# A change to a kernel

A Trainium2 kernel in raw Bass. Each change is traced through the code before it is run; then its result is given, and at the end why.

## The inputs

From the reference program:

~~~python
D_MODEL = 1024
BATCH = 1
SEQ = 256
DEPTH = 2
GRID_W = 64
CTX_LEN = 256
RWKV_HEADS = 8
RWKV_HEAD_DIM = 64
RWKV_WIDTH = RWKV_HEADS * RWKV_HEAD_DIM
DECAY_LORA = 64
AAA_LORA = 64
GATE_LORA = 128
N_DIR = 2
GN_EPS = 64e-5
MLA_HEADS = 8
QK_NOPE = 64
QK_ROPE = 32
QK_HEAD = QK_NOPE + QK_ROPE
V_HEAD = 64
MLA_WIDTH = MLA_HEADS * V_HEAD
Q_LORA = 384
KV_LORA = 128
ROPE_AXIS = QK_ROPE // 2
ROPE_THETA = 10000.0
Q_BLOCK = 128
FNO_GROUPS = 8
FNO_GROUP_DIM = 64
FNO_WIDTH = FNO_GROUPS * FNO_GROUP_DIM
N_BRANCH = 3
N_RWKV_IN = 3 * RWKV_WIDTH + N_DIR * DECAY_LORA + N_DIR * AAA_LORA + GATE_LORA
N_MLA_IN = Q_LORA + KV_LORA + QK_ROPE
N_IN = N_RWKV_IN + N_MLA_IN + FNO_WIDTH + N_BRANCH * D_MODEL
IN_SPLITS = (N_RWKV_IN, N_RWKV_IN + N_MLA_IN, N_RWKV_IN + N_MLA_IN + FNO_WIDTH)
FFN_HIDDEN = ((8 * D_MODEL + 3 * 256 - 1) // (3 * 256)) * 256
RMS_EPS = 1e-6
kernel_name = "hybrid_rwkv7_mla_fnet_dit_block"
~~~

The reference program's inputs, by name, type and shape:

~~~text
x: float32 [1, 256, 1024]
c: float32 [1, 1024]
ctx: float32 [1, 256, 1024]
c_ctx: float32 [1024]
w_mod: float32 [2, 1024, 6144]
b_mod: float32 [2, 6144]
g_norm1: float32 [2, 1024]
w_in: float32 [2, 1024, 6048]
mu_prev: float32 [2, 1920]
mu_next: float32 [2, 1920]
w0: float32 [2, 2, 512]
w2: float32 [2, 2, 64, 512]
a0: float32 [2, 2, 512]
a2: float32 [2, 2, 64, 512]
k_k: float32 [2, 512]
k_a: float32 [2, 512]
r_k: float32 [2, 8, 64]
g2: float32 [2, 128, 512]
gn_w: float32 [2, 512]
gn_b: float32 [2, 512]
w_rwkv_o: float32 [2, 512, 1024]
g_cq: float32 [2, 384]
g_ckv: float32 [2, 128]
w_uq: float32 [2, 384, 768]
w_ukv: float32 [2, 128, 1024]
g_qn: float32 [2, 96]
g_kn: float32 [2, 96]
w_mla_o: float32 [2, 512, 1024]
w_fno: float32 [2, 512, 1024]
w_out: float32 [2, 1024, 1024]
g_norm2: float32 [2, 1024]
w_ffn_in: float32 [2, 1024, 5632]
w_ffn_out: float32 [2, 2816, 1024]
~~~

## The kernel

This version passes the check below. Parts that the changes do not touch are left out, as marked.

~~~python
from contextlib import ExitStack
import concourse.bass as bass
import numpy as np
from concourse import mybir
FP32 = mybir.dt.float32
FP32R = mybir.dt.float32r
ACT = mybir.ActivationFunctionType
ALU = mybir.AluOpType
AX = mybir.AxisListType
P = 128
D = 1024
DT = D // P
SEQ = 256
CTX = 256
TOK = CTX + SEQ
DEPTH = 2
GRID_W = 64
HEADS = 8
HD = 64
PAIRS = HEADS // 2
WIDTH = HEADS * HD
NDIR = 2
Z_R, Z_K, Z_V, Z_W, Z_A, Z_G = 0, 4, 8, 12, 13, 14
Z_TILES = 15
# ... lines 25 to 33 left out
C_GATE = C_FNO + WIDTH
# ... lines 35 to 47 left out
VEC_ROWS = [("g_norm1", 8), ("g_norm2", 8), ("mu_prev", 15), ("mu_next", 15), ("w0", 8), ("a0", 8),
            ("k_k", 4), ("k_a", 4), ("r_k", 4), ("gn_w", 4), ("gn_b", 4), ("g_cq", 3), ("g_ckv", 1)]
# ... lines 50 to 56 left out
def shape_constants():
# ... lines 58 to 79 left out
    for axis, pos in enumerate((t // GRID_W, t % GRID_W)):
# ... lines 81 to 93 left out
        earlier = (lambda a, b: a < b) if d == 0 else (lambda a, b: a > b)
# ... lines 95 to 115 left out
    def mark(self, ins):
        self.made += Signal.trips
        return ins.then_inc(self.sem, 1)
# ... lines 119 to 131 left out
def build_in(ctx, nc, ins, out, debug):
    def sb(name, shape):
        return ctx.enter_context(nc.sbuf_tensor(name, shape, FP32))
    def sig(name):
        return Signal(ctx, nc, name)
# ... lines 137 to 155 left out
    ka_rest = sb("ka_rest", [P, PAIRS])
    g_head = sb("g_head", [QK, 2])
    w2_sb = sb("w2_sb", [P, WIDTH])
    a2_sb = sb("a2_sb", [P, WIDTH])
    g2_sb = sb("g2_sb", [P, WIDTH])
    DEC = [sb(f"decay_{d}", [HD, HEADS]) for d in range(NDIR)]
    DEC_KEPT = [sb(f"decay_kept_{d}", [HD, HEADS]) for d in range(NDIR)]
    BANK = ctx.enter_context(nc.psum_tensor("BANK", [P, 8, 512], FP32))
    arena = (nc.sbuf_base + 63) // 64 * 64
    arena_n = (nc.sbuf_usable_end - arena) // 64 * 16
    def place(name, at, n, dtype=FP32):
        return nc.alloc_sbuf_tensor_at(name, [P, n], dtype, offset=arena + 4 * at)[:]
    def parts(name, at, tiles, n=TOK):
        return [place(f"{name}_{x}", at + i * tiles * n, tiles * n, FP32R).rearrange("p (k t) -> p k t", t=n)
                for i, x in enumerate(("high", "low"))]
    WORK0 = SLOTS * SLOT
    RING = place("RING", 0, SLOTS * SLOT).rearrange("p (s n) -> p s n", s=SLOTS)
# ... lines 173 to 175 left out
    WORK = place("WORK", WORK0, WORK_N)
    HS = parts("H", H0, DT)
    WS2 = parts("W", W0, CHUNKS, CHUNK_W)
    def carve(mem, at, *shape):
        n = 1
        for s in shape:
            n *= s
        flat = mem[:, at:at + n]
        if len(shape) == 1:
            return flat
        names = "abcd"[:len(shape)]
        return flat.rearrange(f"p ({' '.join(names)}) -> p {' '.join(names)}",
                              **{k: s for k, s in zip(names[1:], shape[1:])})
    def v(name, i):
        at = VEC_AT[name][0] + i
        return vec[:, at:at + 1]
# ... lines 192 to 225 left out
    class Chunks:
# ... lines 227 to 234 left out
        def issue(self, sp, ahead=None):
            last = {load: c for c, (load, *_) in enumerate(self.chunks)}
            self.loads.issue(sp, lambda i: low_ready(last[i] + 1 - self.early) if last[i] >= self.early else None, ahead)
# ... lines 238 to 243 left out
        def make_high(self, act, c):
            self.loads.arrived(act, self.chunks[c][0])
            high_ready.mark(nc.scalar.activation(self.part(0, c), self.raw(c), ACT.Copy))
        def make_low(self, c):
            low_ready.mark(nc.vector.tensor_tensor(self.part(1, c), self.raw(c), self.part(0, c).bitcast(FP32), ALU.subtract))
# ... lines 249 to 253 left out
        def low(self, dve, c):
            if self.early <= c < len(self.chunks):
                dve.wait_ge(*high_ready(c + 1 - self.early))
                self.make_low(c)
        def arrived(self, pe, c):
            if c >= self.early:
                pe.wait_ge(*low_ready(c + 1 - self.early))
            return self.part(0, c), self.part(1, c)
        def high_ahead(self, act, before=None):
# ... lines 263 to 267 left out
        def low_ahead(self, dve, before=None):
            done = len(before.chunks) - before.early if before else 0
            for c in range(CHUNKS):
                dve.wait_ge(*high_ready(done + c + 1))
# ... lines 272 to 283 left out
    pe_sig, act_sig, dve_sig, pool_sig = sig("pe_step"), sig("act_step"), sig("dve_step"), sig("pool_step")
# ... lines 285 to 290 left out
    h_ready = sig("h_ready")
    product = sig("product")
    evacuated = sig("evacuated")
# ... lines 294 to 296 left out
    high_ready = sig("weights_high")
    low_ready = sig("weights_low")
# ... lines 299 to 308 left out
    tokens_in = carve(WORK, 0, 4, D)
    c_rows = carve(WORK, 4 * D, P)[0:2 * DT]
# ... lines 311 to 361 left out
    def modulation(l, w, ahead):
        mod_rows = carve(WORK, 0, 4, 4 * P)
        n0 = rows_loaded["n"]
        rows_loaded["n"] += len(VEC_ROWS) + 1
        with stage() as block:
# ... lines 367 to 370 left out
            def _(pool):
# ... lines 372 to 378 left out
                pool.dma_start(w2_sb[:], ins["w2"][l].rearrange("d r c -> (d r) c")).then_inc(small_in, 16)
                pool.dma_start(a2_sb[:], ins["a2"][l].rearrange("d r c -> (d r) c")).then_inc(small_in, 16)
# ... lines 381 to 385 left out
            def _(pe):
                for g in range(GROUPS + 1):
                    if g < GROUPS:
                        if g >= 4:
                            pe.wait_ge(*evacuated(g - 3))
# ... lines 391 to 396 left out
                    if g >= 1:
                        pe.wait_ge(*evacuated(g))
# ... lines 399 to 407 left out
            def _(act):
                for c in range(CHUNKS):
                    w.high(act, c)
                for g in range(GROUPS):
# ... lines 412 to 416 left out
                    evacuated.mark(nc.scalar.activation(mod_rows[0:2, g % 4], BANK[0:2, 4 + g % 4], ACT.Copy))
            @block.vector
            def _(dve):
# ... lines 420 to 427 left out
                dve_sig.mark(nc.vector.tensor_tensor(mu_self[:], vec[:, mp:mp + Z_TILES], vec[:, mn:mn + Z_TILES], ALU.add))
                ka = VEC_AT["k_a"][0]
                dve_sig.mark(nc.vector.tensor_scalar(ka_rest[:], vec[:, ka:ka + PAIRS], -1.0, 1.0, ALU.mult, ALU.add))
                dve.wait_ge(*dve_sig(4))
                nc.vector.tensor_scalar(mu_self[:], mu_self[:], -1.0, 1.0, ALU.mult, ALU.add)
                dve.wait_ge(*turned_out(GROUPS))
                flat = mod[:].rearrange("p q k s -> p (q k) s")
                dve_sig.mark(nc.vector.tensor_tensor(flat, BANK[:, 2, 0:2 * N_BMOD].rearrange("p (m s) -> p m s", s=2),
                                                     bmod[:].unsqueeze(2).to_broadcast([P, N_BMOD, 2]), ALU.add))
                dve.wait_ge(*dve_sig(5))
                for which, dst, g in ((1, scale_1, "g_norm1"), (4, scale_2, "g_norm2")):
                    at = VEC_AT[g][0]
                    dve_sig.mark(nc.vector.tensor_scalar(dst[:], mod[:, which], 1.0, None, ALU.add))
# ... lines 441 to 443 left out
    def norm(scale, shift, t0, ahead, save=False):
        n = TOK - t0
        sq = carve(WORK, 0, DT, TOK)
        rms = carve(WORK, DT * TOK, TOK)
        segs = [s for s in range(2) if s * CTX >= t0]
        cells = [(k, s) for k in range(DT) for s in segs]
        with stage() as block:
            @block.scalar
            def _(act):
# ... lines 453 to 457 left out
                for i, (k, s) in enumerate(cells):
# ... lines 459 to 468 left out
            def _(dve):
                dve.wait_ge(*sums(1))
                dve_sig.mark(nc.vector.tensor_scalar(rms[:, t0:], BANK[:, 0, 0:n], 1.0 / D, RMS_EPS, ALU.mult, ALU.add))
# ... lines 472 to 476 left out
                for i in range(len(cells) + LAG):
# ... lines 478 to 482 left out
                    if i >= LAG:
# ... lines 484 to 486 left out
                        h_ready.mark(nc.vector.scalar_tensor_tensor(HS[1][:, k, a:b], sq[:, k, a:b], shift[:, k, s:s + 1],
                                                                    HS[0][:, k, a:b].bitcast(FP32), ALU.add, ALU.subtract))
            @block.sync
            def _(sp):
                if save:
                    sp.wait_ge(*h_ready(len(cells)))
# ... lines 493 to 496 left out
    Z = carve(WORK, 0, Z_TILES, TOK)
    def rwkv_weights(l):
        return Chunks([k_tiles(ins["w_in"][l], c, min(c + 2 * P, N_RWKV_IN)) for c in range(0, N_RWKV_IN, 2 * P)],
                      [(m // 2, 0, DT, (m % 2) * P, P) for m in range(Z_TILES)], lambda c: product(c + 1))
    def project_rwkv(l, w):
        with stage() as block:
# ... lines 503 to 507 left out
            def _(pe):
                for m in range(Z_TILES):
                    wm = w.arrived(pe, m)
                    if m >= 4:
                        pe.wait_ge(*evacuated(m - 3))
                    for k in range(DT):
                        last = product3(BANK[:, m % 4], [x[:, k] for x in wm], [x[:, k] for x in HS], k == 0, k == DT - 1)
                    product.mark(last)
            @block.scalar
            def _(act):
                for c in range(CHUNKS):
                    w.high(act, c)
                for m in range(Z_TILES):
                    act.wait_ge(*product(m + 1))
                    first_cut.mark(nc.scalar.activation(Z[:, m], BANK[:, m % 4], ACT.Copy, scale=mu_self[:, m:m + 1]))
                    w.high(act, m + CHUNKS)
            @block.vector
            def _(dve):
                for c in range(CHUNKS):
                    w.low(dve, c)
                for m in range(Z_TILES):
                    z = Z[:, m].rearrange("p (s t) -> p s t", s=2)
                    raw = BANK[:, m % 4].rearrange("p (s t) -> p s t", s=2)
                    dve.wait_ge(*first_cut(m + 1))
                    dve_sig.mark(nc.vector.scalar_tensor_tensor(z[:, :, 1:], raw[:, :, :SEQ - 1], v("mu_prev", m), z[:, :, 1:],
                                                                ALU.mult, ALU.add))
                    dve.wait_ge(*dve_sig(m + 1))
                    evacuated.mark(nc.vector.scalar_tensor_tensor(z[:, :, :SEQ - 1], raw[:, :, 1:], v("mu_next", m),
                                                                  z[:, :, :SEQ - 1], ALU.mult, ALU.add))
                    w.low(dve, m + CHUNKS)
        Signal.end_stage()
    F0 = Z_TILES * TOK
    KK = carve(WORK, F0, PAIRS, TOK)
    KD = [carve(WORK, F0 + (1 + d) * WIDTH * 4, PAIRS, TOK) for d in range(NDIR)]
    BB = [carve(WORK, F0 + (3 + d) * WIDTH * 4, PAIRS, TOK) for d in range(NDIR)]
    INCL = [carve(WORK, F0 + (5 + d) * WIDTH * 4, PAIRS, TOK) for d in range(NDIR)]
    EXCL = [carve(WORK, F0 + (7 + d) * WIDTH * 4, PAIRS, TOK) for d in range(NDIR)]
    WORK_USED = F0 + 9 * WIDTH * 4
    Y = carve(WORK, Z_K * TOK, PAIRS, TOK)
    r_flat = RING.rearrange("p s n -> p (s n)")
    def features():
# ... lines 549 to 563 stand in the diff
                for j in range(PAIRS):
                    act.wait_ge(*scaled(j + 1))
                    squares.mark(nc.scalar.activation(sqk[:, j], KK[:, j], ACT.Square))
                act.wait_ge(*sums(1))
                first_cut.mark(nc.scalar.activation(head_rows, BANK[0:HEADS, 4], ACT.Sqrt))
                n = 0
                for out, bias in ((EXCL, "w0"), (BB, "a0")):
                    for j in range(PAIRS):
                        for d in range(NDIR):
                            n += 1
                            act.wait_ge(*product(n))
                            gate_ready.mark(nc.scalar.activation(out[d][:, j], BANK[:, n % 4], ACT.Sigmoid, bias=v(bias, d * PAIRS + j)))
                act_sig.mark(nc.scalar.activation(Z[:, Z_G], Z[:, Z_G], ACT.Sigmoid))
            @block.tensor
            def _(pe):
                for j in range(PAIRS):
                    pe.wait_ge(*squares(j + 1))
# ... lines 581 to 587 stand in the diff
                            if n == 1:
# ... lines 589 to 597 stand in the diff
            @block.vector
# ... lines 599 to 604 stand in the diff
                inverse_rms.mark(nc.vector.reciprocal(head_rows, head_rows))
                dve.wait_ge(*pool_sig(2))
                c = 1
                for d in range(NDIR):
                    for j in range(PAIRS):
                        dve.wait_ge(*gate_ready(NDIR * j + d + 1))
                        c += 1
                        dve_sig.mark(nc.vector.tensor_tensor_scan(INCL[d][:, j], chunk_start, EXCL[d][:, j], 0.0, ALU.mult, ALU.add))
                    dve.wait_ge(*dve_sig(c))
                    nc.vector.tensor_tensor(EXCL[d], INCL[d], EXCL[d], ALU.subtract)
                for j in range(PAIRS):
# ... lines 616 to 632 stand in the diff
    def scratch(*shape):
        n = 1
        for s in shape:
            n *= s
        for i, (mem, at, end) in enumerate(free):
            if at + n <= end:
                free[i] = (mem, at + n, end)
                return carve(mem, at, *shape)
        raise ValueError(f"no room for {shape}: {[(a, e) for _, a, e in free]}")
    QR = [scratch(PAIRS, 2, HD) for _ in range(NDIR)]
    BK = [scratch(2, PAIRS, HD) for _ in range(NDIR)]
    VF = [scratch(PAIRS, HD) for _ in range(NDIR)]
    T2 = [scratch(2, PAIRS, HD) for _ in range(NDIR)]
    QRG = [scratch(HEADS, 2, HD) for _ in range(NDIR)]
    STATE_V = [scratch(HEADS, HD) for _ in range(NDIR)]
    SA_V = [scratch(HEADS, HD) for _ in range(NDIR)]
    BK_TOK = [scratch(HEADS, HD) for _ in range(NDIR)]
    ARB = [scratch(HEADS, HD) for _ in range(NDIR)]
    SD = [scratch(HEADS, HD) for _ in range(NDIR)]
    EXPO = scratch(2, PAIRS, HD)
    EXPS = [scratch(3, PAIRS, HD) for _ in range(NDIR)]
    LTS = [scratch(PAIRS, HD) for _ in range(NDIR)]
    LM = [scratch(PAIRS, HD) for _ in range(NDIR)]
    X1 = [scratch(PAIRS, HD) for _ in range(NDIR)]
    WS = [scratch(PAIRS, HD) for _ in range(NDIR)]
    UP, DOWN = slice(0, HD), slice(HD, P)
    s_expo = sig("exponents_ready")
    s_exp = sig("exps_ready")
    s_exp_used = [sig(f"exps_used_{i}") for i in range(2)]
    s_qr = [sig(f"qr_ready_{d}") for d in range(NDIR)]
    s_ops = [sig(f"operands_ready_{d}") for d in range(NDIR)]
    s_qr2 = [sig(f"qr_kept_{d}") for d in range(NDIR)]
    s_gram = [sig(f"gram_{d}") for d in range(NDIR)]
    s_lts = [sig(f"lt_kept_{d}") for d in range(NDIR)]
    s_gram_out = [sig(f"gram_out_{d}") for d in range(NDIR)]
    s_bk_tok = [sig(f"bk_token_major_{d}") for d in range(NDIR)]
    s_v = [sig(f"values_kept_{d}") for d in range(NDIR)]
    s_v_tok = [sig(f"v_token_major_{d}") for d in range(NDIR)]
    s_lm = [sig(f"level_mask_{d}") for d in range(NDIR)]
    s_x1 = [sig(f"x1_product_{d}") for d in range(NDIR)]
    s_x1_out = [sig(f"x1_out_{d}") for d in range(NDIR)]
    s_tx = [sig(f"merge_product_{d}") for d in range(NDIR)]
    s_t = [sig(f"inverse_merged_{d}") for d in range(NDIR)]
    s_w = [sig(f"w_product_{d}") for d in range(NDIR)]
    s_w_out = [sig(f"w_out_{d}") for d in range(NDIR)]
    s_sa_v = [sig(f"values_doubled_{d}") for d in range(NDIR)]
    s_sa = [sig(f"sa_product_{d}") for d in range(NDIR)]
    s_sa_out = [sig(f"sa_out_{d}") for d in range(NDIR)]
    s_y = [sig(f"y_product_{d}") for d in range(NDIR)]
    s_add = [sig(f"state_product_decayed_{d}") for d in range(NDIR)]
    s_ds = [sig(f"state_product_{d}") for d in range(NDIR)]
    s_y_out = [sig(f"y_added_{d}") for d in range(NDIR)]
# ... lines 685 to 690 stand in the diff
    with stage() as block:
        @block.sync
        def _(sp):
            for s in scan_signals:
                sp.sem_inc(s.sem, 1)
                s.made += 1
    Signal.end_stage()
    NL = LEVELS - 1
    N = SEG_CHUNKS
    def lanes(mask):
        return mask.unsqueeze(1).to_broadcast([P, PAIRS, HD])
    STEPS = 2 * N
    def chunk_of(d, i):
        return CHUNK * i if d == 0 else (CHUNK * (N - 1) + (TOK - CHUNK) * i) % TOK
    def scan(context_y):
        y0 = 0 if context_y else N
        def tokens(eng, d, i):
            t = chunk_of(d, i)
            return t if isinstance(i, int) else eng.snap(t, min_val=0, max_val=TOK - CHUNK)
        def run(eng, step):
            for first, end, need_y in ((0, N, context_y), (N, STEPS - 1, True)):
                Signal.trips = end - first
                with eng.Fori(first, end) as i:
                    step(i, need_y, True)
                Signal.trips = 1
            step(STEPS - 1, True, False)
        def level_mask(d, l):
            return masks[:, d, 1 + l]
        def at_step(s, i, k=1, n=0):
            return s.sem, s.base + k * i + n
        first_half = lambda d: slice(HD // 2 * d, HD // 2 * (d + 1))
        later_half = lambda d: first_half(1 - d)
        def of_head(h, half):
            return slice(h * HD + half.start, h * HD + half.stop)
        B_L, B_LT, B_G, B_S = 0, 1, 2, 3
        by_head = lambda tile, h: (tile.rearrange("p (j h) t -> p j h t", h=2)[:, :, h] if len(tile.shape) == 3 else
                                   tile.rearrange("p (j h) q t -> p j h q t", h=2)[:, :, h])
        pairs = lambda bank, a: BANK[:, bank, a:a + HALF].rearrange("p (j t) -> p j t", j=PAIRS)
        with stage() as block:
            @block.gpsimd
            def _(pool):
                def operands(i, t, d):
                    pool.wait_ge(*at_step(s_gram[d], i, 3))
                    pool.wait_ge(*at_step(s_bk_tok[d], i))
                    pool.wait_ge(*at_step(s_exp, i, 2, d + 1))
                    hold(pool, "pool")
                    s_ops[d].mark(nc.gpsimd.tensor_tensor(BK[d][:, 1], KD[d][:, :, bass.ds(t, CHUNK)], EXPS[d][:, 2], ALU.mult))
                def step(i, need_y, more):
                    t = [tokens(pool, d, i + 1) for d in range(NDIR)] if more else None
                    for d in range(NDIR):
                        pool.wait_ge(*at_step(s_st[d], i))
                        pool.wait_ge(*at_step(s_exp, i, 2, d + 1))
                        hold(pool, "pool")
                        nc.gpsimd.tensor_copy(DEC_KEPT[d][:], DEC[d][:])
                        s_sd[d].mark(nc.gpsimd.tensor_tensor(SD[d][UP], STATE_V[d][UP], DEC[d][:].unsqueeze(2).to_broadcast([HD, HEADS, HD]), ALU.mult))
                    for l in range(1, LEVELS):
                        for d in range(NDIR):
                            if l == 1:
                                pool.wait_ge(*at_step(s_lts[d], i, 1, 1))
                            pool.wait_ge(*at_step(s_x1[d], i, NL, l - 1))
                            s_lm[d].mark(nc.gpsimd.tensor_tensor(LM[d], LTS[d], lanes(level_mask(d, l)), ALU.mult))
                        if more and l in (3, 5):
                            d = (l - 3) // 2
                            operands(i + 1, t[d], d)
# ... lines 755 to 760 stand in the diff
                def exps(i, t, d):
                    if d == 1:
                        act.wait_ge(*at_step(s_expo, i, 1, 1))
                    act.wait_ge(*at_step(s_ops[d], i))
                    act.wait_ge(*at_step(s_qr[d], i))
                    at = bass.ds(t, CHUNK)
                    e = EXPS[d]
                    excl = EXCL[0][:, :, at] if d == 0 else EXPO[:, 1]
                    incl = INCL[0][:, :, at] if d == 0 else EXPO[:, 0]
                    nc.scalar.activation(e[:, 0], excl, ACT.Exp, scale=-KAPPA)
                    nc.scalar.activation(e[:, 1], incl, ACT.Exp, scale=-KAPPA)
                    nc.scalar.activation(e[:, 2], incl, ACT.Exp, scale=KAPPA)
                    act.wait_ge(*at_step(s_sd[d], i))
                    for h, rows in enumerate((UP, DOWN)):
                        last = nc.scalar.activation(DEC[d][:].rearrange("p (j h) -> p j h", h=2)[:, :, h:h + 1],
                                                    INCL[d][rows, :, bass.ds(t + (CHUNK - 1), 1)], ACT.Exp, scale=-KAPPA)
                    s_exp.mark(last)
                def step(i, need_y, more):
                    here = [tokens(act, d, i) for d in range(NDIR)]
                    t = [tokens(act, d, i + 1) for d in range(NDIR)] if more else None
                    for d in range(NDIR):
                        act.wait_ge(*at_step(s_gram[d], i, 3, 1))
                        act.wait_ge(*at_step(s_lm[d], i, NL))
                        s_lts[d].mark(nc.scalar.activation(LTS[d], BANK[:, 4 * d + B_LT].rearrange("p (j q t) -> p j q t", j=PAIRS, q=2)[:, :, 0], ACT.Copy))
                    for d in range(NDIR):
                        act.wait_ge(*at_step(s_v_tok[d], i))
                        s_v[d].mark(nc.scalar.activation(VF[d], Z[:, Z_V:Z_V + PAIRS, bass.ds(here[d], CHUNK)], ACT.Copy))
                    for l in range(1, LEVELS):
                        for d in range(NDIR):
                            act.wait_ge(*at_step(s_x1[d], i, NL, l))
                            cols = slice(0, HD) if l < NL else first_half(d)
                            s_x1_out[d].mark(nc.scalar.activation(X1[d][:, :, cols], pairs(4 * d + B_L, 0)[:, :, cols], ACT.Copy))
                        if more and l in (2, 4):
# ... lines 794 to 802 left out
                    for d in range(NDIR):
                        act.wait_ge(*at_step(s_sa[d], i, 1, 1))
                        for h, rows in enumerate((UP, DOWN)):
# ... lines 806 to 811 left out
            def _(dve):
# ... lines 813 to 838 left out
                def operands(i, t, d):
# ... lines 840 to 845 left out
                    nc.vector.tensor_tensor(BK[d][:, 0], BB[d][:, :, at], e[:, 2], ALU.mult)
                    nc.vector.tensor_tensor(QR[d][:, :, 0], KK[:, :, at], e[:, 0], ALU.mult)
                    s_qr[d].mark(nc.vector.tensor_tensor(QR[d][:, :, 1], Z[:, Z_R:Z_R + PAIRS, at], e[:, 1], ALU.mult))
                def keep(i, d):
                    dve.wait_ge(*at_step(s_ds[d], i))
                    dve.wait_ge(*at_step(s_qr[d], i, 1, 1))
                    for h, rows in enumerate((UP, DOWN)):
                        last = nc.vector.tensor_copy(by_head(QRG[d][UP], h), QR[d][rows])
                    s_qr2[d].mark(last)
                def step(i, need_y, more):
                    here = [tokens(dve, d, i) for d in range(NDIR)] if need_y else None
                    t = [tokens(dve, d, i + 1) for d in range(NDIR)] if more else None
                    for d in range(NDIR):
                        lt = BANK[:, 4 * d + B_LT].rearrange("p (j q t) -> p j q t", j=PAIRS, q=2)
                        dve.wait_ge(*at_step(s_lts[d], i, 1, 1))
                        for h, rows in enumerate((UP, DOWN)):
# ... lines 862 to 864 left out
                        nc.vector.tensor_tensor(T2[d][:, 0], pairs(4 * d + B_L, 0), lanes(masks[:, d, 0]), ALU.mult)
                        s_first[d].mark(nc.vector.tensor_tensor(T2[d][:, 1], LTS[d], lanes(masks[:, d, 1]), ALU.mult))
                        dve.wait_ge(*at_step(s_first[d], i, 1, 1))
                        s_t[d].mark(nc.vector.tensor_tensor(T2[d].rearrange("p q j t -> p (q j) t"), T2[d].rearrange("p q j t -> p (q j) t"),
                                                            eye_heads[:].unsqueeze(1).to_broadcast([P, 2 * PAIRS, HD]), ALU.add))
                    for d in range(NDIR):
                        dve.wait_ge(*at_step(s_gram[d], i, 3, 3))
                        for h, rows in enumerate((UP, DOWN)):
                            last = nc.vector.tensor_tensor(
                                by_head(QRG[d][DOWN], h).rearrange("p j q t -> p j (q t)"),
                                BANK[rows, 4 * d + B_G].rearrange("p (j n) -> p j n", j=PAIRS),
                                masks[rows, d, LEVELS + 1:LEVELS + 3].rearrange("p q t -> p (q t)").unsqueeze(1).to_broadcast([HD, PAIRS, 2 * HD]),
                                ALU.mult)
                        s_gram_out[d].mark(last)
                    for l in range(1, LEVELS):
                        for d in range(NDIR):
                            dve.wait_ge(*at_step(s_tx[d], i, NL, l))
                            dve.wait_ge(*at_step(s_t[d], i, LEVELS, l))
                            if l < LEVELS - 1:
                                s_t[d].mark(nc.vector.tensor_tensor(T2[d].rearrange("p q j t -> p (q j t)"), T2[d].rearrange("p q j t -> p (q j t)"),
                                                                    BANK[:, 4 * d + B_LT], ALU.subtract))
                            else:
                                for h in range(2):
                                    rows, cols = of_head(h, first_half(d)), later_half(d)
                                    last = nc.vector.tensor_tensor(T2[d][rows, 1, :, cols], T2[d][rows, 1, :, cols],
                                                                   pairs(4 * d + B_LT, HALF)[rows, :, cols], ALU.subtract)
                                s_t[d].mark(last)
                        if l in (1, 2):
                            turn_bk(i, l - 1)
                        if l in (3, 4):
                            turn_v(i, l - 3)
                        if more and l == 3:
                            operands(i + 1, t[0], 0)
                            exponents(i + 1, t[1])
# ... lines 899 to 904 stand in the diff
                            dve.wait_ge(*at_step(s_y_out[1 - d], i - y0, 1, d))
                            hold(dve, "dve")
                            s_y_out[d].mark(nc.vector.tensor_tensor(Y[:, :, at], Y[:, :, at], pairs(4 * d + B_G, 0), ALU.add))
                    for d in range(NDIR):
                        dve.wait_ge(*at_step(s_sd[d], i, 1, 1))
                        dve.wait_ge(*at_step(s_ds[d], i, 1, 1))
                        s_add[d].mark(nc.vector.tensor_tensor(STATE_V[d][UP], BANK[UP, 4 * d + B_S].rearrange("p (g t) -> p g t", g=HEADS),
                                                              DEC_KEPT[d][:].unsqueeze(2).to_broadcast([HD, HEADS, HD]), ALU.mult))
                        dve.wait_ge(*at_step(s_add[d], i, 1, 1))
                        s_st[d].mark(nc.vector.tensor_tensor(STATE_V[d][UP], STATE_V[d][UP], SD[d][UP], ALU.add))
                        if more:
                            keep(i + 1, d)
                nc.vector.memset(STATE_V[0][UP], 0.0)
                s_init.mark(nc.vector.memset(STATE_V[1][UP], 0.0))
                exponents(0, chunk_of(1, 0))
                for d in range(NDIR):
                    operands(0, chunk_of(d, 0), d)
                    keep(0, d)
                run(dve, step)
            @block.tensor
            def _(pe):
                def each(bank, at, width, lhs, rhs):
                    for j in range(PAIRS):
                        for rows in (UP, DOWN):
                            last = nc.tensor.matmul(BANK[rows, bank, at + j * width:at + (j + 1) * width],
                                                    lhs(j)[rows], rhs(j)[rows], start=True, stop=True)
                    return last
                def heads():
                    return [(2 * j + h, j, rows) for j in range(PAIRS) for h, rows in enumerate((UP, DOWN))]
                def halves(bank, at, out_rows, out_cols, lhs, rhs, k_rows):
                    for j in range(PAIRS):
                        for h in range(2):
                            k = of_head(h, k_rows)
                            last = nc.tensor.matmul(BANK[of_head(h, out_rows), bank, at + j * HD + out_cols.start:at + j * HD + out_cols.stop],
# ... lines 939 to 1009 left out
    def rwkv_output(l, t0, ahead):
        n = TOK - t0
        A1 = carve(WORK, F0 + 6 * WIDTH * 4, PAIRS, TOK)
        A2 = carve(WORK, F0 + 7 * WIDTH * 4, PAIRS, TOK)
        head_rows = carve(WORK, F0 + 5 * WIDTH * 4 + 2 * TOK, TOK)[0:HEADS]
        A3 = carve(WORK, F0 + 8 * WIDTH * 4, PAIRS, TOK)
        A4 = carve(WORK, WORK_USED, PAIRS, TOK)
        with stage() as block:
# ... lines 1018 to 1024 left out
            def _(pe):
                for j in range(PAIRS):
                    sums.mark(nc.tensor.matmul(BANK[:, j, 0:n], head_ones[:], Y[:, j, t0:], start=True, stop=True))
                for j in range(PAIRS):
                    pe.wait_ge(*scaled(j + 1))
                    product.mark(nc.tensor.matmul(BANK[:, 4 + j, 0:n], head_ones[:], A1[:, j, t0:], start=True, stop=True))
# ... lines 1031 to 1036 left out
                for j in range(PAIRS):
                    pe.wait_ge(*evacuated(j + 1))
                    product.mark(nc.tensor.matmul(BANK[:, 4 + j, 0:n], g2_sb[:, j * P:(j + 1) * P], Z[:, Z_G, t0:], start=True, stop=True))
                pe.wait_ge(*inverse_rms(1))
                for j in range(PAIRS):
                    h_ready.mark(nc.tensor.matmul(BANK[:, j, 0:n], spread_heads[:, j], head_rows[:, 0:n], start=True, stop=True))
            @block.scalar
            def _(act):
                for j in range(PAIRS):
                    act.wait_ge(*dve_sig(3 * j + 3))
                    squares.mark(nc.scalar.activation(A2[:, j, t0:], Y[:, j, t0:], ACT.Square))
                act.wait_ge(*merged(1))
                inverse_rms.mark(nc.scalar.activation(head_rows[:, 0:n], head_rows[:, 0:n], ACT.Sqrt))
                for j in range(PAIRS):
                    act.wait_ge(*gate_ready(j + 1))
                    high_ready.mark(nc.scalar.activation(O_R[0][:, j, t0:], A4[:, j, t0:], ACT.Copy))
            @block.vector
            def _(dve):
                c = 0
                for j in range(PAIRS):
                    dve_sig.mark(nc.vector.tensor_tensor(A1[:, j, t0:], KD[0][:, j, t0:], KD[1][:, j, t0:], ALU.add))
# ... lines 1058 to 1060 left out
                    scaled.mark(nc.vector.tensor_tensor(A1[:, j, t0:], A1[:, j, t0:], Z[:, Z_R + j, t0:], ALU.mult))
                    dve.wait_ge(*sums(j + 1))
                    dve_sig.mark(nc.vector.scalar_tensor_tensor(Y[:, j, t0:], BANK[:, j, 0:n], -1.0 / HD, Y[:, j, t0:], ALU.mult, ALU.add))
                c = 3 * PAIRS
                for j in range(PAIRS):
                    dve.wait_ge(*product(j + 1))
                    evacuated.mark(nc.vector.tensor_tensor(A3[:, j, t0:], BANK[:, 4 + j, 0:n], Z[:, Z_V + j, t0:], ALU.mult))
                dve.wait_ge(*sums(PAIRS + 1))
                c += 1
                dve_sig.mark(nc.vector.tensor_scalar(head_rows[:, 0:n], BANK[0:HEADS, 0, 0:n], 1.0 / HD, GN_EPS, ALU.mult, ALU.add))
                dve.wait_ge(*dve_sig(c))
                merged.mark(nc.vector.reciprocal(head_rows[:, 0:n], head_rows[:, 0:n]))
                for j in range(PAIRS):
                    dve.wait_ge(*h_ready(j + 1))
                    c += 1
                    dve_sig.mark(nc.vector.scalar_tensor_tensor(Y[:, j, t0:], Y[:, j, t0:], v("gn_w", j), BANK[:, j, 0:n], ALU.mult, ALU.mult))
                    dve.wait_ge(*dve_sig(c))
                    c += 1
                    dve_sig.mark(nc.vector.scalar_tensor_tensor(Y[:, j, t0:], Y[:, j, t0:], v("gn_b", j), A3[:, j, t0:], ALU.add, ALU.add))
                    dve.wait_ge(*dve_sig(c))
                    dve.wait_ge(*product(PAIRS + j + 1))
                    gate_ready.mark(nc.vector.tensor_tensor(A4[:, j, t0:], Y[:, j, t0:], BANK[:, 4 + j, 0:n], ALU.mult))
                for j in range(PAIRS):
                    dve.wait_ge(*high_ready(j + 1))
                    nc.vector.tensor_tensor(O_R[1][:, j, t0:], A4[:, j, t0:], O_R[0][:, j, t0:].bitcast(FP32), ALU.subtract)
        Signal.end_stage()
    ZM = carve(WORK, 0, 5, TOK)
    QH = carve(WORK, 5 * TOK, HEADS, TOK)
    KHD = carve(WORK, (5 + HEADS) * TOK, HEADS, TOK)
    VT = carve(WORK, (5 + 2 * HEADS) * TOK, 4, WIDTH)
# ... lines 1091 to 1095 left out
    MT = carve(WORK, M1, 4, TOK)
    assert WORK0 + M1 + 5 * TOK <= W0, (M1, W0)
    MLA_ORDER = (3, 2, 0, 1, 4)
    def mla_weights(l):
        wi = ins["w_in"][l]
        sources = [k_tiles(wi, C_MLA + 256, C_MLA + 512), k_tiles(wi, C_MLA, C_MLA + 256), k_tiles(wi, C_MLA + 512, C_FNO)]
        return Chunks(sources, [(0, 0, DT, P, P), (0, 0, DT, 0, P), (1, 0, DT, 0, P), (1, 0, DT, P, P), (2, 0, DT, 0, QK_ROPE)],
                      lambda c: product(c + 1))
# ... lines 1104 to 1106 left out
    def mla_project(l, w, ahead):
        groups = (((3,), KV_LORA, "g_ckv"), ((2, 0, 1), Q_LORA, "g_cq"))
        sq = carve(WORK, 5 * TOK, 6, TOK)
        with stage() as block:
# ... lines 1111 to 1114 left out
            def _(pe):
                def sum_group(g, first):
                    tiles = groups[g][0]
                    for i, m in enumerate(tiles):
# ... lines 1119 to 1121 left out
                for c, m in enumerate(MLA_ORDER):
# ... lines 1123 to 1126 left out
                    product.mark(last)
# ... lines 1128 to 1132 left out
            def _(act):
# ... lines 1134 to 1138 left out
                for c, m in enumerate(MLA_ORDER):
                    rows = P if m < 4 else QK_ROPE
                    act.wait_ge(*product(c + 1))
                    if m < 4:
                        squares.mark(nc.scalar.activation(sq[:, m], BANK[:, m], ACT.Square))
                    evacuated.mark(nc.scalar.activation(ZM[0:rows, m], BANK[0:rows, m], ACT.Copy))
# ... lines 1145 to 1149 left out
            def _(dve):
                def scale(g):
                    tiles, _, gname = groups[g]
                    dve.wait_ge(*inverse_rms(g + 1))
                    for m in tiles:
                        dve.wait_ge(*evacuated(MLA_ORDER.index(m) + 1))
# ... lines 1156 to 1158 left out
                for g, (_, width, _) in enumerate(groups):
                    dve.wait_ge(*sums(g + 1))
                    dve_sig.mark(nc.vector.tensor_scalar(sq[:, 4 + g], BANK[:, 5 + g], 1.0 / width, RMS_EPS, ALU.mult, ALU.add))
# ... lines 1162 to 1167 left out
    def mla_heads(l, tq, loads):
# ... lines 1169 to 1178 left out
        with stage() as block:
            @block.gpsimd
            def _(pool):
                h_ready.mark(nc.gpsimd.memset(spread, 0.0))
                pool.wait_ge(*h_ready(1))
                h_ready.mark(nc.gpsimd.affine_select(out=spread, in_=spread, compare_op=ALU.not_equal, fill=1.0, base=0,
                                                     pattern=[[-1, 2 * HEADS], [0, QK]], channel_multiplier=1))
                for u in range(U):
# ... lines 1187 to 1189 left out
                    pool_sig.mark(nc.gpsimd.tensor_tensor(dst(u)[:, CTX:], dst(u)[:, CTX:], tmp(u), ALU.add))
            @block.tensor
            def _(pe):
                for u in range(U + 1):
                    if u < U:
                        kind, h = units[u]
                        if u >= 2:
                            pe.wait_ge(*evacuated(u - 1))
# ... lines 1198 to 1205 left out
                        product.mark(last)
# ... lines 1207 to 1217 left out
                pe.wait_ge(*h_ready(2))
# ... lines 1219 to 1232 left out
            def _(act):
                for u in range(U):
# ... lines 1235 to 1237 left out
                    act.wait_ge(*product(u + 1))
                    if kind == "k":
                        act.wait_ge(*first_cut(h + 1))
                    evacuated.mark(nc.scalar.activation(dst(u)[0:rows, t:], BANK[0:rows, u % 2, t:], ACT.Copy))
                    act.wait_ge(*evacuated(u + 1))
# ... lines 1243 to 1251 left out
            def _(dve):
# ... lines 1253 to 1255 left out
                dve_sig.mark(nc.vector.tensor_scalar(roots, BANK[0:U, 2], 1.0 / QK, RMS_EPS, ALU.mult, ALU.add))
# ... lines 1257 to 1271 left out
    def attention(tq, ahead):
# ... lines 1273 to 1277 left out
        stat = carve(WORK, M1 + 4 * TOK, 3, 2 * len(units) + 1)
        SCORES = (0, 1, 6, 7)
        with stage() as block:
# ... lines 1281 to 1284 left out
            def _(pe):
                for u in range(-1, U + 2):
                    if u + 1 < U:
# ... lines 1288 to 1290 left out
                        product.mark(nc.tensor.matmul(BANK[:, SCORES[(u + 1) % 4], 0:keys(u + 1)], QH[0:QK, h, q * P:(q + 1) * P],
# ... lines 1292 to 1299 left out
                    if u >= 2:
                        h, q = units[u - 2]
                        rows = slice((h % 2) * VH, (h % 2 + 1) * VH)
                        pe.wait_ge(*turned_out(u - 1))
                        if u >= 4:
                            pe.wait_ge(*evacuated(u - 3))
# ... lines 1306 to 1311 left out
            def _(dve):
                c = 0
                for u in range(U + 2):
# ... lines 1315 to 1320 left out
                    if u < U:
                        dve.wait_ge(*product(u + 1))
# ... lines 1323 to 1326 left out
                    if u >= 2:
                        h, q = units[u - 2]
                        rows = slice((h % 2) * VH, (h % 2 + 1) * VH)
                        dve.wait_ge(*sums(u - 1))
                        o = [x[rows, h // 2, q * P:(q + 1) * P] for x in O_M]
                        high_ready.mark(nc.vector.tensor_copy(o[0], BANK[rows, 4 + u % 2, 0:P]))
                        dve.wait_ge(*high_ready(u - 1))
                        evacuated.mark(nc.vector.tensor_tensor(o[1], BANK[rows, 4 + u % 2, 0:P], o[0].bitcast(FP32), ALU.subtract))
# ... lines 1335 to 1349 left out
    ZF = carve(WORK, TILES, PAIRS, TOK)
    UF = carve(WORK, 2 * TILES, PAIRS, 4, 2 * P)
# ... lines 1352 to 1354 left out
    dft_feature = carve(WORK, M1, 2 * P)
    dft_token = carve(WORK, M1 + 2 * P, 2, 2 * SEQ)
    def fourier_weights(l):
        wi = ins["w_in"][l]
        return Chunks([k_tiles(wi, C_FNO, C_FNO + 256), k_tiles(wi, C_FNO + 256, C_FNO + 512)],
                      [(m // 2, 0, DT, (m % 2) * P, P) for m in range(PAIRS)], lambda c: product(c + 1))
    def fourier(l, t0, w, ahead):
        n = TOK - t0
        tiles = list(range(t0 // P, 4))
        with stage() as block:
# ... lines 1365 to 1370 left out
            def _(pe):
                for m in range(PAIRS):
# ... lines 1373 to 1375 left out
                    product.mark(last)
                pe.wait_ge(dft_in, 32 * (l + 1))
                i = 0
                for m in range(PAIRS):
                    pe.wait_ge(*evacuated(m + 1))
# ... lines 1381 to 1399 left out
            def _(act):
                for c in range(PAIRS):
                    w.high(act, c)
                for m in range(PAIRS):
                    act.wait_ge(*product(m + 1))
                    evacuated.mark(nc.scalar.activation(ZF[:, m, t0:], BANK[:, m, 0:n], ACT.Copy))
# ... lines 1406 to 1433 left out
    def merge_weights(l):
        wi = ins["w_in"][l]
        sources, chunks = [], []
        for i, (mm, b) in enumerate(steps):
# ... lines 1438 to 1441 left out
        return Chunks(sources, chunks, lambda c: pe_sig(c // 3 * 2 + c % 3 + 1) if c % 3 < 2 else product(c // 3 * 2 + 2))
    def merge(l, t0, w, ahead):
# ... lines 1444 to 1448 left out
        with stage() as block:
# ... lines 1450 to 1453 left out
            def _(pe):
                for i, (mm, b) in enumerate(steps):
# ... lines 1456 to 1464 left out
                    for m in range(2):
# ... lines 1466 to 1471 left out
                        product.mark(last)
            @block.scalar
            def _(act):
                for c in range(CHUNKS):
                    w.high(act, c)
                for i, (mm, b) in enumerate(steps):
# ... lines 1478 to 1493 left out
            def _(dve):
                for c in range(CHUNKS):
                    w.low(dve, c)
                for i, (mm, b) in enumerate(steps):
                    for m in range(2):
                        w.low(dve, 3 * (i + 1) + m)
                    for m in range(2):
                        u = 2 * i + m
                        dve.wait_ge(*gate_ready(u + 1))
                        dve.wait_ge(*product(u + 1))
                        if b == 0:
                            if mm > 0:
                                dve.wait_ge(*h_ready(2 * (mm - 1) + m + 1))
# ... lines 1507 to 1509 left out
                    if b == 2:
                        for m in range(2):
                            dve.wait_ge(*merged(2 * mm + m + 1))
                            h_ready.mark(nc.vector.tensor_tensor(MERGE[1][:, 2 * mm + m, t0:], total(m),
# ... lines 1514 to 1517 left out
            def _(pool):
                for i, (mm, b) in enumerate(steps):
                    for m in range(2):
                        u = 2 * i + m
                        if b > 0:
# ... lines 1523 to 1525 left out
                            pool_sig.mark(nc.gpsimd.tensor_tensor(total(m), total(m), gate(u), ALU.add))
        ahead.early = CHUNKS
        Signal.end_stage()
    def add_to_stream(dve, m, bank, which, t0, mark):
        for s in range(t0 // CTX, 2):
            a = s * CTX
            last = nc.vector.scalar_tensor_tensor(X[:, m, a:a + CTX], BANK[:, bank, a - t0:a - t0 + CTX], mod[:, which, m, s:s + 1],
                                                  X[:, m, a:a + CTX], ALU.mult, ALU.add)
        mark(last)
    def out_weights(l):
        return Chunks([k_tiles(ins["w_out"][l], c, c + 2 * P) for c in range(0, D, 2 * P)],
                      [(m // 2, 0, DT, (m % 2) * P, P) for m in range(DT)], lambda c: product(c + 1))
    def project_out(l, t0, w, ahead):
        n = TOK - t0
        with stage() as block:
# ... lines 1541 to 1544 left out
            def _(pe):
                for m in range(DT):
# ... lines 1547 to 1549 left out
                    product.mark(last)
# ... lines 1551 to 1555 left out
            def _(dve):
                for c in range(CHUNKS):
                    w.low(dve, c)
                for m in range(DT):
                    dve.wait_ge(*product(m + 1))
                    add_to_stream(dve, m, m, 2, t0, evacuated.mark)
# ... lines 1562 to 1566 left out
    def ffn_in_weights(l):
# ... lines 1568 to 1571 left out
        return Chunks(sources, [(u // 2 * 2 + g, 0, DT, (u % 2) * P, P) for u in range(FT) for g in range(2)],
                      lambda c: (product if c % 2 else pe_sig)(c // 2 + 1))
    def ffn_in(l, t0, w, ahead):
        n = TOK - t0
        tile = lambda u: FTMP[:, u % 2, 0:n]
        with stage() as block:
# ... lines 1578 to 1581 left out
            def _(pe):
                for u in range(FT):
                    for g in range(2):
# ... lines 1585 to 1589 left out
                        (pe_sig if g == 0 else product).mark(last)
            @block.scalar
            def _(act):
                for c in range(CHUNKS):
                    w.high(act, c)
                for u in range(FT):
                    act.wait_ge(*pe_sig(u + 1))
                    w.high(act, 2 * u + CHUNKS)
                    if u >= 2:
                        act.wait_ge(*evacuated(u - 1))
# ... lines 1600 to 1605 left out
            def _(dve):
                for c in range(CHUNKS):
                    w.low(dve, c)
                for u in range(FT):
                    w.low(dve, 2 * u + CHUNKS)
                    dve.wait_ge(*gate_ready(u + 1))
                    dve.wait_ge(*product(u + 1))
# ... lines 1613 to 1615 left out
                    evacuated.mark(nc.vector.tensor_tensor(HID[1][:, u, t0:], tile(u), HID[0][:, u, t0:].bitcast(FP32), ALU.subtract))
# ... lines 1617 to 1619 left out
    def ffn_out_weights(l):
        wo = ins["w_ffn_out"][l].rearrange("(k p) n -> p k n", p=P)
        return Chunks([wo[:, k:k + 2, :] for k in range(0, FT, 2)], [(k // 2, k % 2, 1, 0, D) for k in range(FT)],
                      lambda c: slot_used(c + 1) if c < FT - 1 else product(DT))
    def ffn_out(l, t0, w, ahead):
        n = TOK - t0
        with stage() as block:
# ... lines 1627 to 1630 left out
            def _(pe):
                for k in range(FT):
                    wk = w.arrived(pe, k)
                    for m in range(DT):
                        last = product3(BANK[:, m, 0:n], [x[:, 0, m * P:(m + 1) * P] for x in wk], [x[:, k, t0:] for x in HID],
                                        k == 0, k == FT - 1)
                        if k == FT - 1:
                            product.mark(last)
# ... lines 1639 to 1647 left out
            def _(dve):
                for c in range(FT):
                    w.low(dve, c)
                for m in range(DT):
                    dve.wait_ge(*product(m + 1))
                    add_to_stream(dve, m, m, 5, t0, evacuated.mark)
# ... lines 1654 to 1681 left out
    result = carve(WORK, 0, 2, D)
# ... lines 1683 to 1714 left out
~~~

## The check

Each version is built for the chip and then run in the instruction-level simulator with its race detector on. The run must end, and the outputs must be finite and agree with the reference within bounds. A version can fail by a data race, a semaphore race, a deadlock, NaN or inf, wrong values, a read of memory that it has not written, or a refusal by the build. The simulator fills memory that was never written with NaN and refuses most reads of bytes that still belong to an earlier tile.

## Change 1, to the kernel above

~~~diff
--- before.py
+++ after.py
@@ -549,15 +549,20 @@
         sqk = carve(r_flat, 0, PAIRS, TOK)
         head_rows = carve(r_flat, PAIRS * TOK, TOK)[0:HEADS]
         chunk_start = carve(r_flat, (PAIRS + 1) * TOK, TOK)
+        gate_w = carve(r_flat, (PAIRS + 2) * TOK, 2, NDIR, WIDTH)
+        of_dir = lambda d: slice(d * HD, (d + 1) * HD)
         with stage() as block:
             @block.gpsimd
             def _(pool):
+                for x in range(2):
+                    high_ready.mark(nc.gpsimd.memset(gate_w[:, x], 0.0))
                 pool_sig.mark(nc.gpsimd.memset(chunk_start, 1.0))
                 pool.wait_ge(*pool_sig(1))
                 pool_sig.mark(nc.gpsimd.memset(chunk_start.rearrange("p (c t) -> p c t", t=CHUNK)[:, :, 0:1], 0.0))
-                for d in range(NDIR):
-                    pool.wait_ge(*h_ready(d + 1))
-                    evacuated.mark(nc.gpsimd.tensor_tensor(KD[d], KD[d], Z[:, Z_K:Z_K + PAIRS], ALU.mult))
+                for j in range(PAIRS):
+                    for d in range(NDIR):
+                        pool.wait_ge(*h_ready(NDIR * j + d + 1))
+                        nc.gpsimd.tensor_tensor(KD[d][:, j], KD[d][:, j], Z[:, Z_K + j], ALU.mult)
             @block.scalar
             def _(act):
                 act_sig.mark(nc.scalar.activation(Z[:, Z_W], Z[:, Z_W], ACT.Tanh))
@@ -581,7 +586,8 @@
                     last = nc.tensor.matmul(BANK[0:HEADS, 4], pick_heads[:, j], sqk[:, j], start=(j == 0), stop=(j == PAIRS - 1))
                 sums.mark(last)
                 n = 0
-                for w, z in ((w2_sb, Z_W), (a2_sb, Z_A)):
+                for x, z in enumerate((Z_W, Z_A)):
+                    pe.wait_ge(*low_ready(x + 1))
                     for j in range(PAIRS):
                         for d in range(NDIR):
                             n += 1
@@ -589,9 +595,8 @@
                                 pe.wait_ge(*act_sig(1))
                             if n > 4:
                                 pe.wait_ge(*gate_ready(n - 4))
-                            product.mark(nc.tensor.matmul(BANK[:, n % 4], w[d * 64:(d + 1) * 64, j * P:(j + 1) * P],
-                                                          Z[d * 64:(d + 1) * 64, z], start=True, stop=True))
-                    if w is w2_sb:
+                            product.mark(nc.tensor.matmul(BANK[:, n % 4], gate_w[:, x, d, j * P:(j + 1) * P], Z[:, z], start=True, stop=True))
+                    if x == 0:
                         pe.wait_ge(*inverse_rms(1))
                         for j in range(PAIRS):
                             merged.mark(nc.tensor.matmul(BANK[:, 4 + j], spread_heads[:, j], head_rows, start=True, stop=True))
@@ -599,6 +604,11 @@
             def _(dve):
                 for j in range(PAIRS):
                     scaled.mark(nc.vector.tensor_scalar(KK[:, j], Z[:, Z_K + j], v("k_k", j), None, ALU.mult))
+                for x, w in enumerate((w2_sb, a2_sb)):
+                    dve.wait_ge(*high_ready(x + 1))
+                    for d in range(NDIR):
+                        last = nc.vector.tensor_copy(gate_w[of_dir(d), x, d], w[of_dir(d)])
+                    low_ready.mark(last)
                 dve.wait_ge(*first_cut(1))
                 dve_sig.mark(nc.vector.tensor_scalar(head_rows, head_rows, 1e-12, None, ALU.max))
                 dve.wait_ge(*dve_sig(1))
@@ -616,17 +626,13 @@
                     dve.wait_ge(*merged(j + 1))
                     c += 1
                     dve_sig.mark(nc.vector.tensor_tensor(KK[:, j], KK[:, j], BANK[:, 4 + j], ALU.mult))
-                for d in range(NDIR):
-                    for j in range(PAIRS):
+                dve.wait_ge(*dve_sig(c))
+                for j in range(PAIRS):
+                    for d in range(NDIR):
                         dve.wait_ge(*gate_ready(NDIR * PAIRS + NDIR * j + d + 1))
-                        last = nc.vector.tensor_scalar(KD[d][:, j], BB[d][:, j], v("k_a", j), ka_rest[:, j:j + 1], ALU.mult, ALU.add)
-                    h_ready.mark(last)
-                dve.wait_ge(*dve_sig(c))
-                for d in range(NDIR):
-                    dve.wait_ge(*h_ready(d + 1))
-                    nc.vector.tensor_tensor(BB[d], BB[d], KK, ALU.mult)
-                dve.wait_ge(*evacuated(NDIR))
-                nc.vector.memset(Y, 0.0)
+                        h_ready.mark(nc.vector.tensor_scalar(KD[d][:, j], BB[d][:, j], v("k_a", j), ka_rest[:, j:j + 1], ALU.mult, ALU.add))
+                        dve.wait_ge(*h_ready(NDIR * j + d + 1))
+                        nc.vector.tensor_tensor(BB[d][:, j], BB[d][:, j], KK[:, j], ALU.mult)
         Signal.end_stage()
     HALF = PAIRS * HD
     free = [(r_flat, 0, SLOTS * SLOT), (WORK, Z_W * TOK, Z_G * TOK), (WORK, WORK_USED, WORK_N)]
@@ -685,6 +691,7 @@
     s_sd = [sig(f"state_decayed_{d}") for d in range(NDIR)]
     s_st = [sig(f"state_new_{d}") for d in range(NDIR)]
     s_init = sig("state_cleared")
+    y_clear = sig("y_cleared")
     s_first = [sig(f"first_level_{d}") for d in range(NDIR)]
     scan_signals = [s_expo, s_exp, s_init, *s_qr, *s_ops, *s_qr2, *s_gram, *s_lts, *s_gram_out, *s_bk_tok, *s_add, *s_v, *s_v_tok, *s_sa_v, *s_lm, *s_x1, *s_x1_out,
                     *s_tx, *s_t, *s_w, *s_w_out, *s_sa, *s_sa_out, *s_y, *s_ds, *s_y_out, *s_sd, *s_st, *s_first]
@@ -755,6 +762,7 @@
                 pool.wait_ge(*s_init(1))
                 for d in range(NDIR):
                     operands(0, chunk_of(d, 0), d)
+                y_clear.mark(nc.gpsimd.memset(Y, 0.0))
                 run(pool, step)
             @block.scalar
             def _(act):
@@ -899,6 +907,7 @@
                         if more and l == 5:
                             operands(i + 1, t[1], 1)
                     if need_y:
+                        dve.wait_ge(*y_clear(1))
                         for d in range(NDIR):
                             at = bass.ds(here[d], CHUNK)
                             dve.wait_ge(*at_step(s_y[d], i - y0, 1, 1))
~~~

### Trace

1. The diff, hunk by hunk.
- Features head: adds `gate_w`, carved from `r_flat` at 6*512 = 3072 with 2*2*512 = 2048 floats, ending at 5120. Pool gains two memsets that mark `high_ready`. The KD multiply becomes eight per-pair ops, and its `evacuated` mark goes.
- PE: waits `low_ready(x + 1)`; matmul operands become `gate_w[:, x, d, ...]` and `Z[:, z]` over all 128 rows.
- DVE start: four copies from `w2_sb`/`a2_sb` into `gate_w`, marking `low_ready` twice.
- DVE tail: pair-major order, `h_ready` marked eight times, BB multiplied per pair; the `evacuated(NDIR)` wait and Y memset are removed.
- Scan: new signal `y_clear`, a Pool memset of Y before `run`, and a DVE wait before the Y additions.

2. Space and aliasing of `gate_w`. `sqk` covers 0..2048, `head_rows` 2048..2560, `chunk_start` 2560..3072, so `gate_w` overlaps none of these. Does 5120 fit `SLOTS * SLOT`? A slot takes a `k_tiles` load of 8*256 = 2048 floats, so three slots would hold 6144. The definition of `SLOTS` is left out and the exact bound cannot be formed. Can weight loads be landing there? The scan's `free` list takes `r_flat` from 0 to its end, and `features()` takes no load object, so the ring is already idle scratch in this span. The size remains a residual risk.

3. Shapes. `gate_w[of_dir(d), x, d]` is [64, 512] at partitions 64d..64d+63. `w[of_dir(d)]` is [64, 512] at the same partitions, because the load used `"d r c -> (d r) c"`. These are fp32 SBUF copies on DVE with one tensor input each, so the two-input quadrant hazard that the Trainium skill describes cannot make them its first instruction.

4. Is `gate_w` fully written before PE reads it? Pool zeroes all 128 partitions of half x, then marks. DVE waits `high_ready(1)`, copies d = 0 and d = 1, and marks `low_ready` on the second. It repeats with `high_ready(2)`. DVE's queue is strict FIFO by the Trainium skill and the mark rides on the later copy of that queue, the same form as `last` in `keep`. PE waits `low_ready(1)` before n = 1 and `low_ready(2)` before n = 9. For d = 0, rows 64..127 hold zero from the memset; for d = 1, rows 0..63 do. No NaN hole remains.

5. Arithmetic of the K = 128 matmul. For x = 0, `Z[:, Z_W]` had Tanh over all rows, guarded by `act_sig(1)` at n = 1. For x = 1, `Z[:, Z_A]` comes whole from the projection stage. Zero rows times finite rows add nothing, so each product equals the old 64-row one. Operands are [128, 128] and [128, 512], and the output is one 512-float bank, n % 4. The `gate_ready(n - 4)` guard remains: n = 5 reuses bank 1 after gate 1 was read, n = 16 reuses bank 0 after gate 12.

6. Are `w2_sb` and `a2_sb` ordered for the new reader, DVE? PE used to read them here with no DMA wait in this stage. The wait therefore precedes the stage, in lines left out, and a stage end lies between. A stage-wide join covers DVE as much as PE.

7. `high_ready` and `low_ready` are shared with `Chunks`. Can another increment satisfy these waits? All of features is visible: only Pool marks `high_ready`, and only DVE marks `low_ready`. Chunk counts such as `high_ready(c + 1 - self.early)` are relative to a stage, and `Signal.end_stage()` closes each one; `rwkv_output` already mixes its own `high_ready` marks this way.

8. Circular waits at the start. DVE needs `high_ready`, which Pool marks with no prior wait. ACT squares need `scaled`, marked before the copies. PE needs squares, then `low_ready(1)`; DVE has marked both `low_ready` before it waits `first_cut(1)`, which ACT gives after `sums(1)`. PE's `inverse_rms(1)` needs DVE past `first_cut`. At x = 1 `low_ready(2)` is already present. No cycle.

9. DVE tail counts. `c` starts at 1, rises by 4 per direction to 9, then by 4 for KK to 13; `dve_sig(13)` is waited before any BB multiply reads KK. At j = 0, d = 0 the gate index is 8 + 0 + 1 = 9, ACT's first BB write. At j = 1, d = 1 it is 8 + 2 + 2 = 12. At j = 3, d = 1 it is 16, the last. `h_ready` reaches 1, 4 and 8 at those trips. The wait after each mark closes the write to BB[d][:, j] against the KD op still reading it.

10. Pool's KD. The same index NDIR*j + d + 1 with j outer matches DVE's marking order, so KD[d][:, j] is written before Pool scales it. Each Pool op uses the same partitions in and out, so the cross-core hazard in the Trainium skill does not arise. No one else in the stage reads KD. Does losing the completion mark matter? The scan reads KD on Pool in later stages, with a separate semaphore-init stage between. The old DVE tail also left its last BB multiply and Y memset unmarked, so the stage end was already the closing join, though its code is not shown.

11. Removed `evacuated(NDIR)` guarded Y's memset against Pool's reads of Z_K, since Y is `carve(WORK, Z_K * TOK, ...)`. The memset is now on Pool after those reads, two stage ends later. `evacuated` has no other wait in features.

12. Y in the scan. Z_K is not in `free`, and the printed scan reads Z only at `Z_R` and `Z_V`. Pool memsets Y after `operands(0, ...)`; DVE waits `y_clear(1)` before the first `Y + bank` write. Could Pool stall before the memset while DVE waits? `operands(0)` needs first-step gram, turn and exps, all reached before step 0's Y. Where gram 0 depends on PE and DVE starts, those precede `run` or the `need_y` branch.

13. `y_clear` counting. It is marked before `run`, where `Signal.trips` is 1, so one increment per scan. The DVE wait inside `Fori` is a constant base + 1, at least 1, still met on every trip. Absence from `scan_signals` matters only for `at_step` forms, whose thresholds use i; `y_clear(1)` uses the plain call. In layer two the base has advanced by one and the wait is for 2. When `context_y` is false, the wait merely comes in the second half. One marker and no clear leaves nothing ambiguous.

14. Weighing. No printed line gives a fault. The riskiest new access is PE's full-partition read of `gate_w`, closed by `pe.wait_ge(*low_ready(x + 1))`; next is DVE's Y addition, closed by `dve.wait_ge(*y_clear(1))`. The ring size and the stage-end join are the unseen remainders. The forecast is a pass.

Verdict before the run: it passes the check (chance of passing: 87 in 100).

### Result

The version passed the check.

## Why change 1 passed

A near version failed with a data race:

~~~text
RaceCondition: Serialization hazard (Pool instruction with Q7 core 4 writing SBUF partitions 64-79 then Pool instruction with Q7 core 0 writing SBUF partitions 64-79): the earlier instruction is Pool instruction #28 and engine Pool is only synchronized with Pool instructions through #27 when the current instruction issues; two Q7 cores both reading, or both writing, the same 16 SBUF partitions at the same time can corrupt data and hang the Pool engine (seen on trn2 hardware). Make the Pool engine wait for the earlier instruction's completion before it issues the current one.
Earlier instruction:
[cut]
~~~

From that version to this one:

~~~diff
--- before.py
+++ after.py
@@ -555,11 +555,9 @@
             @block.gpsimd
             def _(pool):
+                for x in range(2):
+                    high_ready.mark(nc.gpsimd.memset(gate_w[:, x], 0.0))
                 pool_sig.mark(nc.gpsimd.memset(chunk_start, 1.0))
                 pool.wait_ge(*pool_sig(1))
                 pool_sig.mark(nc.gpsimd.memset(chunk_start.rearrange("p (c t) -> p c t", t=CHUNK)[:, :, 0:1], 0.0))
-                for x in range(2):
-                    for d in range(NDIR):
-                        last = nc.gpsimd.memset(gate_w[of_dir(1 - d), x, d], 0.0)
-                    high_ready.mark(last)
                 for j in range(PAIRS):
                     for d in range(NDIR):
@@ -590,5 +588,4 @@
                 n = 0
                 for x, z in enumerate((Z_W, Z_A)):
-                    pe.wait_ge(*high_ready(x + 1))
                     pe.wait_ge(*low_ready(x + 1))
                     for j in range(PAIRS):
@@ -609,4 +606,5 @@
                     scaled.mark(nc.vector.tensor_scalar(KK[:, j], Z[:, Z_K + j], v("k_k", j), None, ALU.mult))
                 for x, w in enumerate((w2_sb, a2_sb)):
+                    dve.wait_ge(*high_ready(x + 1))
                     for d in range(NDIR):
                         last = nc.vector.tensor_copy(gate_w[of_dir(d), x, d], w[of_dir(d)])
~~~

The place that could break most easily was the Pool queue around `gate_w`. The near version zeroed only the half each copy leaves, `gate_w[of_dir(1 - d), x, d]`. At d = 0 that operand starts at partition 64, so core 0 writes 64-79. The `chunk_start` memset before it starts at partition 0, so its core 4 writes 64-79. `pool.wait_ge(*pool_sig(1))` covers only the first `chunk_start` memset; the message's #28 fits the second, which is the only write of the stage before the `gate_w` memsets that puts core 4 on 64-79 with no wait after it.

The deciding rule comes from the message: two Pool instructions may not let different Q7 cores write the same 16 partitions without a wait on the earlier one's completion. The GPSIMD page supports part of it: consecutive Pool instructions are no barrier between cores.

Here `memset(gate_w[:, x], 0.0)` starts at partition 0, as does every other Pool operand printed for the stage. Each core therefore keeps its own partitions whatever overlaps.

The full memset now also covers the rows that DVE copies into. `dve.wait_ge(*high_ready(x + 1))` orders that overwrite, and PE's `low_ready` wait then covers both writers, so its own `high_ready` wait could go.

On a chip. No chip run of this version is shown, and a pass in the simulator leaves that open.

The trace in hindsight. Step 4 decided it: memset, `high_ready`, both copies, `low_ready`, PE, in that chain. Three side claims are false, and the verdict does not hang on them. Steps 10 and 11 put the semaphore-init stage between features and the scan ("two stage ends later"), but that `with stage()` stands in the build's own body, and no line between the definition of `features()` and it calls `features()`. It therefore runs before features does, and the printed code shows one stage end between, that of features. Step 12 says that `operands(0)` needs first-step gram and turn, but by `at_step` those two waits at i = 0 ask only for `s.base`; only the `s_exp` wait, with d + 1, asks for work of the first step.

On the Q7 cores, step 10 is thin rather than wrong. "Each Pool op uses the same partitions in and out" does not by itself exclude two instructions with different start partitions, and the start partitions of the memsets were never compared, which is where the near version failed.

Steps 2 (`SLOTS`), 6 (the earlier DMA wait), 12 (PE and part of DVE in the scan) and 13 (how `Signal` keeps its base) rested on left-out lines; so did the stage-end join in step 10. The pass settles these doubts for the simulator: the ring had room, no load raced with it, and `y_clear` neither hung nor raced.

To carry over. When a change adds Pool compute instructions on part of the partitions, compare each operand's start partition with that of the Pool instructions before it: where different starts put different Q7 cores on the same 16 partitions, both reading or both writing them, a completion wait or an explicit drain is needed between the two instructions.
